# A change to a kernel

A Trainium2 kernel in raw Bass. Each change is traced through the code before it is run; then its result is given, and at the end why.

## The inputs

From the reference program:

~~~python
D_MODEL = 1024
BATCH = 1
SEQ = 256
DEPTH = 1
DEC_BATCH = 1
DEC_SEQ = 32
PAST_LEN = 128
CHUNK = 64
D_MIX = D_MODEL
HGRN_WIDTH = D_MIX // 2
HGRN_KDIM = 128
HGRN_HEADS = HGRN_WIDTH // HGRN_KDIM
HGRN_VDIM = HGRN_WIDTH // HGRN_HEADS
CONV_CH = D_MIX - HGRN_WIDTH
CONV_WIDTH = 31
IN_COLS = 4 * HGRN_WIDTH + 2 * CONV_CH
N_EXPERTS = 32
TOP_K = 4
D_FF = D_MODEL
SWIGLU_LIMIT = 7.0
SWIGLU_ALPHA = 1.702
PLE_DIM = 256
MOE_BLOCK = 128
EPS = 1e-6
kernel_name = 'hybrid_hgrn2_conformer_moe_stream_step'
_drawn_inputs = setup_inputs
def setup_inputs(seed: int = 0) -> dict:
    key = jax.random.key(seed)
    ks = jax.random.split(key, 32)
    f32 = jnp.float32
    def nrm(k, shape, scale):
        return jax.random.normal(k, shape, f32) * scale
    def gain(k, shape):
        return 1.0 + nrm(k, shape, 0.05)
    return {
        'x_prompt': nrm(ks[0], (BATCH, SEQ, D_MODEL), 1.0),
        'x_sample': nrm(ks[1], (DEC_BATCH, DEC_SEQ, D_MODEL), 1.0),
        'state_hgrn': nrm(ks[2], (DEPTH, DEC_BATCH, HGRN_HEADS, HGRN_KDIM, HGRN_VDIM), 0.5),
        'cache_conv': nrm(ks[3], (DEPTH, DEC_BATCH, CONV_WIDTH - 1, CONV_CH), 0.5),
        'p_prompt': nrm(ks[4], (DEPTH, BATCH, SEQ, PLE_DIM), 1.0),
        'p_sample': nrm(ks[5], (DEPTH, DEC_BATCH, DEC_SEQ, PLE_DIM), 1.0),
        'norm_mix': gain(ks[6], (DEPTH, D_MODEL)),
        'w_in': nrm(ks[7], (DEPTH, D_MODEL, IN_COLS), D_MODEL ** -0.5),
        'hgrn_lb_logits': nrm(ks[8], (DEPTH + 1, HGRN_WIDTH), 0.5),
        'hgrn_norm': gain(ks[9], (DEPTH, HGRN_WIDTH)),
        'conv_w': nrm(ks[10], (DEPTH, CONV_WIDTH, CONV_CH), CONV_WIDTH ** -0.5),
        'conv_b': nrm(ks[11], (DEPTH, CONV_CH), 0.01),
        'conv_ln_g': gain(ks[12], (DEPTH, CONV_CH)),
        'conv_ln_b': nrm(ks[13], (DEPTH, CONV_CH), 0.01),
        'w_out': nrm(ks[14], (DEPTH, D_MIX, D_MODEL), D_MIX ** -0.5),
        'norm_ffn': gain(ks[15], (DEPTH, D_MODEL)),
        'w_router': nrm(ks[16], (DEPTH, D_MODEL, N_EXPERTS), D_MODEL ** -0.5),
        'b_router': nrm(ks[17], (DEPTH, N_EXPERTS), 0.01),
        'w_gate_up': nrm(ks[18], (DEPTH, N_EXPERTS, D_MODEL, 2 * D_FF), D_MODEL ** -0.5),
        'b_gate_up': nrm(ks[19], (DEPTH, N_EXPERTS, 2 * D_FF), 0.01),
        'w_down': nrm(ks[20], (DEPTH, N_EXPERTS, D_FF, D_MODEL), D_FF ** -0.5),
        'b_down': nrm(ks[21], (DEPTH, N_EXPERTS, D_MODEL), 0.01),
        'w_ple': nrm(ks[22], (DEPTH, PLE_DIM, D_MODEL), PLE_DIM ** -0.5),
        'norm_ple': gain(ks[23], (DEPTH, D_MODEL)),
        'w_ple_gate': nrm(ks[24], (DEPTH, D_MODEL, D_MODEL), D_MODEL ** -0.5),
        'norm_final': gain(ks[25], (D_MODEL,)),
    }
def setup_inputs(seed=0):
    import zlib
    import numpy as np
    out = dict(_drawn_inputs(seed))
    spreads = {}
    factors = {'b_gate_up': 8.0, 'b_down': 8.0, 'norm_ple': 7.537}
    for name, (base, spread) in spreads.items():
        noise = np.random.default_rng([zlib.crc32(name.encode()), seed]).standard_normal(out[name].shape)
        drawn = base * np.exp(spread * noise) if base else spread * noise
        out[name] = __import__('jax').numpy.asarray(drawn.astype(out[name].dtype))
    for name, factor in factors.items():
        out[name] = (out[name] * factor).astype(out[name].dtype)
    return out
~~~

## The kernel

This version passes the check below. Parts that the changes do not touch are left out, as marked.

~~~python
from contextlib import ExitStack
import numpy as np
import concourse.bass as bass
from concourse import mybir
ALU = mybir.AluOpType
ACT = mybir.ActivationFunctionType
F32 = mybir.dt.float32
BF16 = mybir.dt.bfloat16
I32 = mybir.dt.int32
U32 = mybir.dt.uint32
AX = mybir.AxisListType.X
P = 128
D = 1024
DC = D // P
NB = 3
SEQ, DEC = 256, 32
T = SEQ + DEC
ROWS = [P, P, DEC]
H, KD = 4, 128
W = H * KD
CW = 31
PAD = CW - 1
UP = PAD + SEQ + PAD + DEC
# ... lines 24 to 28 left out
E = 32
# ... lines 30 to 34 left out
MORE = SEQ * TOPK // SLOTS + DEC * TOPK // SLOTS
# ... lines 36 to 45 left out
C_ID, C_TRI, C_ONE, C_IOTA, C_MASK, C_EYE, C_OVER = 0, 128, 256, 384, 448, 640, 674
# ... lines 47 to 71 left out
    def link(self, ins):
        self.engine.wait_ge(self.semaphore, self.inc(ins))
def convolve(V, own, chunks, taps, U, out, par, done, ready):
    for w in taps:
        for cc in chunks:
# ... lines 77 to 85 left out
            else:
                V.scalar_tensor_tensor(out=out[:, cc, 0:SEQ], in0=U[:, cc, w:w + SEQ], scalar=tap,
                                       in1=out[:, cc, 0:SEQ], op0=ALU.mult, op1=ALU.add)
                ins = V.scalar_tensor_tensor(out=out[:, cc, SEQ:T], in0=U[:, cc, w + CV - DEC:w + CV],
                                             scalar=tap, in1=out[:, cc, CV - DEC:CV], op0=ALU.mult, op1=ALU.add)
# ... lines 91 to 94 left out
def program(nc, a, o):
    with ExitStack() as ctx:
        def sb(name, cols, dt=F32):
            return ctx.enter_context(nc.sbuf_tensor(name, [P, cols], dt))
        def sem(name):
            return ctx.enter_context(nc.semaphore(name))
        ps = ctx.enter_context(nc.psum_tensor("ps", [P, 8, 512], F32))
        ring = sb("ring", RING * UNIT)
        cst = sb("cst", C_END)
        par = sb("par", R_XG + DC)
# ... lines 105 to 111 stand in the diff
        pT = sb("pT", 2 * T)
        def cs(at, n, rows=P):
            return cst[0:rows, at:at + n]
        ident, tri, ones = cs(C_ID, P), cs(C_TRI, P), cs(C_ONE, P)
# ... lines 116 to 120 left out
        def blocks(x, b=NB):
            return x.rearrange("p (b n) -> p b n", b=b)
        lbt, oml, lb_m, lb_e = sm(H), sm(H), sm(H), sm(2 * H)
        dec = blocks(sm(H * NCH), H)
        ss, rstd, rs4, brow = sm(NB), sm(NB), sm(1), sm(E)
        hss, hrs = sm(NB * H), sm(NB * H)
        lg, top, topf = blocks(sm(NB * E)), blocks(sm(NB * 8)), blocks(sm(NB * 8))
        topi = blocks(sm(NB * 8).bitcast(U32))
        wts, wsum, ntop = blocks(sm(NB * TOPK)), sm(NB), sm(NB)
        msk4 = sm(4 * E)
        msk, gat, htmp = blocks(msk4[:, 0:NB * E]), blocks(sm(NB * E)), blocks(sm(NB * E))
        posm = blocks(sm(NB * (E + 2)))
        cnt, pmax, over = sm(E), sm(PAIRS), sm(OVER * PAIRS)
        lst, lblk, lcode = sm(LIST), sm(LIST), sm(LIST)
        cur, curg, curw = blocks(sm(NB * 2)), blocks(sm(NB * 2)), blocks(sm(NB * 2))
        ARENA = 15248
        arena = sb("arena", ARENA)
        at = [0]
        def ar(n):
            at[0] += n
            assert at[0] <= ARENA, at[0]
            return arena[:, at[0] - n:at[0]]
# ... lines 143 to 146 left out
        U = blocks(U_flat, H)
        cacc = blocks(ar(H * CV), H)
        Qd, Kd = ar(H * T), ar(H * T)
        KdT_flat = ar(NB * W)
        KdT = blocks(KdT_flat)
        St = [ar(W), ar(W)]
        So = ar(W)
        lev = ar(H * T)
        tails = Kd[0:PAD, 0:2 * W]
        par_rows = cacc[:, 0, 0:2 * P]
        gain_rows = cacc[0:4, 1, 0:2 * P]
        crow = Kd[0:PAD, 0:W]
        A_Q = DC * T
        A_CONV = A_Q + 3 * H * T + H * UP
        A_QD = A_CONV + H * CV
        A_ST = A_QD + 2 * H * T + NB * W
# ... lines 163 to 169 stand in the diff
        ple3, X2 = blocks(ple[:, :]), blocks(acc[:, :])
        lq, lk = xs[:, 0:H * T], xs[:, H * T:2 * H * T]
        og = blocks(arena[:, A_Q:A_Q + NB * W])
        osq = blocks(arena[:, A_Q + NB * W:A_Q + 2 * NB * W])
        pr = blocks(xs[:, 2 * H * T:2 * H * T + NB * 256])
# ... lines 175 to 186 stand in the diff
        def ex(n):
# ... lines 188 to 211 stand in the diff
        def by_token(at, n, t):
            return par[:, at:at + n].unsqueeze(2).broadcast_to([P, n, t])
        S = {n: sem(n) for n in (
            "cst_in", "x_in0", "x_in1", "x_in2", "par_in", "w_in_head", "aux_in", "p_in", "raw_in",
# ... lines 216 to 218 left out
            "proj_mm", "ubsig_ready", "u_ready", "f_sig", "q_ready", "v_ready", "gsig_ready", "g_ready",
            "f_ready", "lnf_ready", "c_ready", "ec_ready", "ed_ready", "edx_ready", "qd_ready", "kd_ready",
            "lev_neg", "lev_exp", "lev_q", "lev_k", "lev_mm", "lev_done", "kdt_mm", "kdt_ready",
            "um_mm", "st_ready", "o_mm", "osq_ready", "gated", "hvar", "hsqrt", "mixa_ready", "mixa_mm", "mixa_copied",
# ... lines 223 to 234 stand in the diff
        S["pl_ready"] = [sem(f"pl_ready{i}") for i in range(6)]
        full = [sem(f"ring_full{i}") for i in range(RING)]
        def slot(u):
            return ring[:, (u % RING) * UNIT:(u % RING + 1) * UNIT]
# ... lines 239 to 249 left out
        def _(sp):
            for b in range(NB):
                src, r = ROW_OF[b]
                sp.dma_start(X2[0:ROWS[b], b, :], src[0, r:r + ROWS[b], :]).then_inc(S[f"x_in{b}"], 16)
# ... lines 254 to 264 left out
            def w_in(u, lo, hi, done):
                sp.dma_start(slot(u).rearrange("p (c n) -> p c n", c=DC)[:, :, lo:hi],
                             a["w_in"][0, :, GROUPS[u] * W + lo:GROUPS[u] * W + hi].rearrange(
                                 "(c p) n -> p c n", p=P)).then_inc(done, 16)
            w_in(0, 0, W // 2, S["w_in_head"])
            for r in range(3):
                sp.dma_start(braw[r * E:(r + 1) * E, :], a["b_gate_up"][0]).then_inc(S["raw_in"], 16)
            w_in(0, W // 2, W, full[0])
            for u in range(1, 6):
                w_in(u, 0, W, full[u])
            for n in range(2):
                u = 6 + n
                sp.wait_ge(S["proj_mm"], PROJ_DONE[u - RING])
                sp.dma_start(slot(u).rearrange("p (c n) -> p c n", c=DC),
                             a["w_out"][0, :, n * W:(n + 1) * W].rearrange("(c p) n -> p c n", p=P)
                             ).then_inc(full[u % RING], 16)
            sp.wait_ge(S["proj_mm"], PROJ_DONE[2])
            sp.dma_start(slot(8)[:, 0:2 * D].rearrange("p (c n) -> p c n", c=2),
# ... lines 283 to 305 left out
            sp.wait_ge(S["table_ready"], 1)
# ... lines 307 to 315 left out
            sp.dma_start(slot(LEAD)[:, 0:(DC - EARLY) * W].rearrange("p (c n) -> p c n", n=W),
                         a["w_ple_gate"][0, EARLY * P:D, W:2 * W].rearrange("(c p) n -> p c n", p=P)
                         ).then_inc(full[LEAD % RING], 16)
            sp.wait_ge(S["gath_mm"], steps * 2 + 2)
            sp.dma_start(nfin, a["norm_final"].rearrange("(o n) -> o n", o=1).broadcast_to([P, D])
                         ).then_inc(S["nfin_in"], 16)
            for b in range(NB):
                sp.wait_ge(S[f"y_ready{b}"], 1)
                dst = outs["yp"][0, b * P:(b + 1) * P, :] if b < 2 else outs["ys"][0]
                sp.dma_start(dst, sg[0:ROWS[b], b, :]).then_inc(S["out_done"], 16)
            sp.wait_ge(S["out_done"], 16 * 7)
        @block.tensor
        def _(pe):
            mm, tr = nc.tensor.matmul, nc.tensor.transpose
# ... lines 330 to 470 left out
            def turn_outputs(b):
                n = ROWS[b]
                pe.wait_ge(S["mixa_ready"], b + 1)
                for c in range(4):
                    t = tr(ps[:, O_BANK[b], c * n:(c + 1) * n], og[0:n, b, c * P:(c + 1) * P], cs(C_ID, n, n))
# ... lines 476 to 479 left out
            for s_, lo in enumerate((PAD + SEQ - PAD, UP - PAD)):
                for cc in range(H):
                    t = tr(ps[0:PAD, 3 + s_, cc * P:(cc + 1) * P], U[:, cc, lo:lo + PAD], ident)
# ... lines 483 to 495 left out
            for cc in range(H):
                t = mm(ps[:, 3, 0:T], ones, cacc[:, cc, 0:T], start=(cc == 0), stop=(cc == H - 1))
# ... lines 498 to 501 left out
            for cc in range(H):
                t = mm(ps[:, 4, 0:T], ones, csq[:, cc, :], start=(cc == 0), stop=(cc == H - 1))
# ... lines 504 to 507 left out
            wple = slot(8)[:, 0:2 * D].rearrange("p (c n) -> p c n", c=2)
            pTc = pT[:, :].rearrange("p (c t) -> p c t", c=2)
            def per_layer(i):
                n, b = divmod(i, NB)
                row_block(pTc, wple[:, :, n * W:(n + 1) * W], b, PL_BANK[i], range(2), 1).then_inc(S["pl_mm"], 1)
# ... lines 513 to 517 left out
            def turn_rows(b):
                n = ROWS[b]
                pe.wait_ge(S["x2_ready"], 2 * b + 2)
                for c in range(DC):
                    t = tr(ps[:, TB[b][c // 4], (c % 4) * n:(c % 4 + 1) * n],
# ... lines 523 to 525 left out
            def router(b):
                n = ROWS[b]
                pe.wait_ge(S["x2_lo"], b + 1)
                pe.wait_ge(S["x2_hi"], b + 1)
                for k in range(DC):
                    t = mm(ps[0:n, 3, b * E:(b + 1) * E], hT[:, k, b * P:b * P + n], wr[:, k * E:(k + 1) * E],
# ... lines 532 to 547 left out
            pe.wait_ge(S["wr_ready"], 1)
# ... lines 549 to 553 left out
            pe.wait_ge(S["msk_ready"], 1)
            mm(ps[:, 0, 0:4 * E], tri, msk4, start=True, stop=False, skip_group_check=True)
            for b2 in range(NB):
                t = mm(ps[:, 0, (b2 + 1) * E:4 * E].rearrange("p (b e) -> p b e", e=E), ones,
                       msk[:, b2, :].unsqueeze(1).broadcast_to([P, NB - b2, E]),
                       start=False, stop=(b2 == NB - 1), skip_group_check=True)
            t.then_inc(S["pos_mm"], 1)
            per_layer(5)
# ... lines 562 to 585 stand in the diff
            for b in range(NB):
                t = tr(ps[0:E, 6, b * P:b * P + ROWS[b]], gat[0:ROWS[b], b, :], cs(C_ID, ROWS[b], ROWS[b]))
            t.then_inc(S["gT_mm"], 1)
            pe.wait_ge(S["bd_in"], 16)
            pe.wait_ge(S["bias_ready"], 1)
            def combine(j, b):
# ... lines 592 to 594 left out
                for n in range(2):
                    if b:
                        pe.wait_ge(S["comb_add"], j * 5 + (n + 1))
                    mm(ps[:, QQ + n, :], gw[:, b * P:(b + 1) * P],
                       ybuf[:, n * 512:(n + 1) * 512], start=True, stop=True).then_inc(S["comb_mm"], 1)
            def combine_sample(j):
                pe.wait_ge(S["comb_add"], j * 5 + 4)
                for n in range(2):
                    for q in range(4):
                        t = mm(ps[q * DEC:(q + 1) * DEC, QQ + 1, n * P:(n + 1) * P], gw[:, SEQ:T],
                               ybuf[:, n * 512 + q * P:n * 512 + (q + 1) * P], start=True, stop=True,
                               tile_position=(0, q * DEC), skip_group_check=True)
                t.then_inc(S["comb_mm"], 1)
            def step(j):
                pe.wait_ge(S["oneh_ready"], j + 1)
                pe.wait_ge(S["xt_ev"], j * 2 + 2)
                for e in range(2):
                    for g in range(2):
                        for h in range(2):
                            lo = g * D + h * 512
                            mm(ps[h * 64:h * 64 + 64, G + 2 * e + g, :], oneh[0:96, e * 64:e * 64 + 64],
                               biasb[0:96, lo:lo + 512], start=True, stop=False,
                               tile_position=(0, h * 64), skip_group_check=True)
# ... lines 618 to 620 left out
                def gate_up(k):
# ... lines 622 to 624 left out
                    for c in range(2):
                        for g in range(2):
                            for h in range(2):
                                lo = g * D + h * 512
                                t = mm(ps[h * 64:h * 64 + 64, G + 2 * e + g, :],
                                       xT[:, 2 * kk + c, e * 64:e * 64 + 64], w[:, c, lo:lo + 512],
                                       start=False, stop=(kk == 3 and c == 1),
                                       tile_position=(0, h * 64), skip_group_check=True)
                    t.then_inc(S["unit_done"], 1)
                def turn_hidden(e):
                    pe.wait_ge(S["hid_ready"], j * 2 + e + 1)
                    for r in range(4):
                        t = tr(ps[:, QQ + e, r * P:(r + 1) * P],
                               ubuf[:, 512 * e + r:512 * e + r + 509:4], ident)
                    t.then_inc(S["hidt_mm"], 1)
                def down(k):
# ... lines 641 to 643 left out
                    for c in range(4):
                        for n in range(2):
                            t = mm(ps[n * 64:n * 64 + 64, PP + e, :],
                                   hidT[:, 4 * e + c, half * 64:half * 64 + 64], w[:, c, n * 512:(n + 1) * 512],
                                   start=(half == 0 and c == 0), stop=(half == 1 and c == 3),
                                   tile_position=(0, n * 64), skip_group_check=True)
                    t.then_inc(S["unit_done"], 1)
                gate_up(0)
                gate_up(1)
                pe.wait_ge(S["y_ev"], j * 2 + 2)
                gather(j + 1)
# ... lines 655 to 661 stand in the diff
                combine_sample(j)
                gate_up(6)
                turn_hidden(0)
                gate_up(7)
                pe.wait_ge(S["selg_ready"], j + 1)
                pe.wait_ge(S["comb_add"], j * 5 + 5)
                for b in range(NB):
                    t = tr(ps[:, QQ + 1, b * P:b * P + ROWS[b]], selg[0:ROWS[b], b, :],
                           cs(C_ID, ROWS[b], ROWS[b]))
                t.then_inc(S["gw_mm"], 1)
                pe.wait_ge(S["xt_ev"], j * 2 + 4)
# ... lines 673 to 682 left out
            pe.wait_ge(S["table_ready"], 1)
# ... lines 684 to 690 left out
            for i in range(6):
                b, n = i // 2, i % 2
                if b < 2:
                    t = mm(ps[:, i, :], gw[:, b * P:(b + 1) * P], ybuf[:, n * W:(n + 1) * W], start=True, stop=True)
                else:
                    for q in range(4):
                        t = mm(ps[q * DEC:(q + 1) * DEC, i, 0:P], gw[:, SEQ:T],
                               ybuf[:, n * W + q * P:n * W + (q + 1) * P], start=True, stop=True,
                               tile_position=(0, q * DEC))
                t.then_inc(S["comb_mm"], 1)
            for b in range(NB):
                n = ROWS[b]
                if b < 2:
                    pe.wait_ge(S["comb_add"], steps * 5 + (2, 6)[b])
                for c in range(DC):
                    t = tr(ps[:, T3_BANK[2 * b + c // 4], (c % 4) * n:(c % 4 + 1) * n],
# ... lines 707 to 710 left out
            late = slot(LEAD)[:, 0:(DC - EARLY) * W].rearrange("p (c n) -> p c n", n=W)
# ... lines 712 to 720 left out
        def _(act):
            fn, copy = nc.scalar.activation, nc.scalar.copy
            act.dma_start(crow, a["cache_conv"][0, 0]).then_inc(S["aux_in"], 16)
            act.dma_start(Ss.rearrange("p (h v) -> p h v", h=H),
                          a["state_hgrn"][0, 0].rearrange("h k v -> k h v")).then_inc(S["aux_in"], 16)
            act.dma_start(brow, a["b_router"].broadcast_to([P, E])).then_inc(S["aux_in"], 16)
            for b in range(NB):
                src = a["p_prompt"][0, 0, b * P:(b + 1) * P, :] if b < 2 else a["p_sample"][0, 0]
                act.dma_start(pr[0:ROWS[b], b, :], src).then_inc(S["p_in"], 16)
# ... lines 730 to 736 left out
            def gate_chunks(dst, lo, hi, col):
                act.dma_start(dst[:, lo:hi, :], a["w_ple_gate"][0, lo * P:hi * P, col:col + W].rearrange(
                    "(c p) n -> p c n", p=P)).then_inc(S["gate_in"], 16)
            for b in range(NB):
                act.wait_ge(S[f"x_in{b}"], 16)
                if b == 2:
                    act.wait_ge(S["zero_ready"], 1)
# ... lines 744 to 750 left out
            def rows_out(write, bank, b, n=0):
                if b < 2:
                    return write(slice(0, P), slice(n * W, (n + 1) * W), ps[:, bank, :])
                for q in range(4):
                    ins = write(slice(0, DEC), slice(n * W + q * P, n * W + (q + 1) * P),
                                ps[q * DEC:(q + 1) * DEC, bank, 0:P])
# ... lines 757 to 761 left out
            copy(pT[:, 0:T], ps[:, 1, 0:T])
            copy(pT[:, T:2 * T], ps[:, 2, 0:T])
            copy(U[:, :, PAD + SEQ:PAD + SEQ + PAD],
# ... lines 765 to 778 left out
            for cc in range(H):
                act.wait_ge(S["proj_mm"], 4 + cc + 1)
                copy(h4(qf)[:, cc, :], ps[:, ROUND[(4 + cc) % 6], 0:T]).then_inc(S["q_ready"], 1)
# ... lines 782 to 784 left out
            for b in range(NB):
# ... lines 786 to 788 left out
                copy(KdT[0:ROWS[b], b, :], ps[0:ROWS[b], 1 + b % 2, :]).then_inc(S["kdt_ready"], 1)
            for b in range(NB):
                act.wait_ge(S["proj_mm"], 16 + b + 1)
                rows_out(lambda rows, cols, x: copy(v[rows, b, cols], x), ROUND[(16 + b) % 6], b
                         ).then_inc(S["v_ready"], 1)
            for b in range(NB):
                act.wait_ge(S["proj_mm"], 19 + b + 1)
                rows_out(lambda rows, cols, x: fn(g[rows, b, cols], x, ACT.Sigmoid), ROUND[(19 + b) % 6], b
                         ).then_inc(S["gsig_ready"], 1)
            for b in range(NB):
                act.wait_ge(S["o_mm"], min(4 * b + 4, NCH))
                n = ROWS[b]
                copy(og[0:n, b, :], ps[0:n, O_BANK[b], :])
                for h in range(H):
                    hs = slice(h * KD, (h + 1) * KD)
# ... lines 804 to 809 left out
            for s_ in range(2):
                copy(tails[:, s_ * W:(s_ + 1) * W], ps[0:PAD, 3 + s_, :]).then_inc(S["tail_ready"], 1)
# ... lines 812 to 819 left out
            act.dma_start(outs["cp"][0, 0], tails[:, 0:W]).then_inc(S["out_done"], 16)
            act.dma_start(outs["cs"][0, 0], tails[:, W:2 * W]).then_inc(S["out_done"], 16)
            act.wait_ge(S["mixa_mm"], NB)
            gate_chunks(gate0, FREE, DC, 0)
            gate_chunks(gate1, 0, 3, W)
# ... lines 825 to 827 left out
            def per_layer(i):
                n, b = divmod(i, NB)
                act.wait_ge(S["pl_mm"], i + 1)
                rows_out(lambda rows, cols, x: copy(ple3[rows, b, cols], x), PL_BANK[i], b, n
# ... lines 832 to 835 left out
                act.wait_ge(S["cn_ready"], cc + 1)
                fn(csq[:, cc, :], cacc[:, cc, 0:T], ACT.Sigmoid).then_inc(S["csig_ready"], 1)
            act.wait_ge(S["mixc_ready"], H)
# ... lines 839 to 862 stand in the diff
                copy(hT[:, 4:8, b * P:b * P + n], ps[:, ((3, 4), (1, 2), (5, 6))[b][1], 0:4 * n].rearrange(
                    "p (c t) -> p c t", c=4)).then_inc(S["x2_hi"], 1)
            def square_of(b):
                act.wait_ge(S["x2_ready"], 2 * b + 2)
# ... lines 867 to 908 stand in the diff
                    fn(sgm[:, cols], gbuf[:, cols], ACT.Sigmoid, scale=ALPHA).then_inc(S["sig_ready"], 1)
                    act.wait_ge(S["hidt_mm"], j * 2 + (n + 1))
                    copy(hidT[:, 4 * n:4 * n + 4, :],
                         ps[:, 6 + n, :].rearrange("p (c s) -> p c s", c=4)).then_inc(S["hidt_ev"], 1)
                for e in range(2):
                    act.wait_ge(S["unit_done"], j * PER + 10 + 2 * e)
                    rows = slice(e * 64, e * 64 + 64)
                    copy(ybuf[rows, 0:512], ps[0:64, 4 + e, :])
                    copy(ybuf[rows, 512:D], ps[64:P, 4 + e, :]).then_inc(S["y_ev"], 1)
            with act.Fori(0, PAIRS) as j:
                step(j)
            act.wait_ge(S["table_ready"], 1)
# ... lines 921 to 930 left out
            def gate_rows(b):
                for n in range(2):
                    act.wait_ge(S["pg_mm"], 2 * b + n + 1)
                    bank = PG_BANK[2 * b + n]
                    if b < 2:
                        ins = fn(sg[:, b, n * W:(n + 1) * W], ps[:, bank, :], ACT.Sigmoid, scale=rstd[:, b:b + 1])
                    else:
                        for q in range(4):
                            rows = slice(q * DEC, (q + 1) * DEC)
                            ins = fn(sg[0:DEC, b, n * W + q * P:n * W + (q + 1) * P], ps[rows, bank, 0:P],
# ... lines 941 to 959 left out
        def _(pool):
# ... lines 961 to 963 left out
            for n in range(2):
                cols = slice(n * D, (n + 1) * D)
                raw = braw[:, cols]
                link(nc.gpsimd.tensor_copy(biasb[0:96, cols], raw))
                link(nc.gpsimd.tensor_tensor(bres, raw, biasb[0:96, cols], ALU.subtract))
                link(nc.gpsimd.tensor_copy(biasb[E:2 * E, cols], bres[E:2 * E, :]))
                link(nc.gpsimd.tensor_copy(biasb[2 * E:3 * E, cols], bres[2 * E:3 * E, :]))
                link(nc.gpsimd.tensor_tensor(bres[2 * E:3 * E, :], bres[2 * E:3 * E, :], biasb[2 * E:3 * E, cols],
                                             ALU.subtract))
                last = nc.gpsimd.tensor_copy(biasb[2 * E:3 * E, cols], bres[2 * E:3 * E, :])
                if n == 0:
                    link(last)
                else:
                    last.then_inc(S["bias_ready"], 1)
            for l in range(1, NLEV):
                pool.wait_ge(S["lev_exp"], l)
                if l == 1:
                    pool.wait_ge(S["bias_ready"], 1)
                else:
# ... lines 983 to 995 stand in the diff
            own = Own(dve, S["dve"])
            link = own.link
            def zero_rest(x):
                V.memset(x[DEC:64], 0.0)
                return V.memset(x[64:P], 0.0)
            zero_rest(X2[:, 2, :]).then_inc(S["zero_ready"], 1)
            V.memset(hss, 0.0)
            V.memset(msk4[:, NB * E:4 * E], 0.0)
            def mean(n, b):
                dve.wait_ge(S["sq"], NB * n + b + 1)
                V.tensor_scalar(rstd[:, b:b + 1], ss[:, b:b + 1], 1.0 / D, EPS, ALU.mult, ALU.add
# ... lines 1007 to 1023 left out
            V.tensor_tensor(blocks(lb_e, 2), blocks(pcol(R_LB, 2 * H), 2),
                            lb_m.unsqueeze(1).broadcast_to([P, 2, H]), ALU.subtract).then_inc(S["lb_sub"], 1)
            def columns_with_gain(dst, b, done, ready, banks, gain):
                for n in range(2):
                    t = ROWS[b]
# ... lines 1029 to 1053 left out
            V.tensor_tensor(lev.rearrange("p (i t) -> p i t", t=CH),
                            by_chunk[:, :, CH - 1:CH].broadcast_to([P, H * NCH, CH]), by_chunk, ALU.subtract
                            ).then_inc(S["ed_ready"], 1)
            def exponents(l):
# ... lines 1058 to 1064 left out
                middle = c[:, :, m - 1:m].broadcast_to([P, H * T // (2 * m), m])
                V.tensor_tensor(e[:, :, 0:m], middle, c[:, :, 0:m], ALU.subtract)
                V.tensor_tensor(e[:, :, m:2 * m], c[:, :, m:2 * m], middle, ALU.subtract
                                ).then_inc(S["lev_neg"], 1)
            def level_q(l):
# ... lines 1070 to 1072 left out
                else:
                    dve.wait_ge(S["bias_ready"], 1)
                V.tensor_tensor(lq, qf, lev, ALU.mult).then_inc(S["lev_q"], 1)
            def masked(l):
# ... lines 1077 to 1081 left out
                for lo, n, rows in ((0, 2, P), (2, 1, DEC)):
                    dst = (score if l == 0 else stmp)[0:rows, lo:lo + n]
                    ins = V.tensor_tensor(dst, raw[0:rows, lo:lo + n],
# ... lines 1085 to 1120 left out
            def state(i):
# ... lines 1122 to 1125 left out
                if i == 0:
                    dve.wait_ge(S["bias_ready"], 1)
# ... lines 1128 to 1147 left out
            def gated(b):
                n = ROWS[b]
# ... lines 1150 to 1154 left out
            def over_root(b):
                n = ROWS[b]
# ... lines 1157 to 1163 left out
            def outputs_gain(b):
                n = ROWS[b]
# ... lines 1166 to 1191 left out
            V.tensor_tensor(wrc, wrc, by_token(R_FFN, DC, E), ALU.mult).then_inc(S["wr_ready"], 1)
            dve.wait_ge(S["out_done"], 64)
            V.memset(gw[E:2 * E, :], 0.0)
            V.memset(gw[2 * E:P, :], 0.0).then_inc(S["gw_zero"], 1)
# ... lines 1196 to 1200 left out
            link(V.scalar_tensor_tensor(out=cv, in0=ps[:, 3, 0:T].unsqueeze(1).broadcast_to([P, H, T]),
                                        scalar=-1.0 / W, in1=cv, op0=ALU.mult, op1=ALU.add))
# ... lines 1203 to 1206 left out
            V.tensor_scalar(croot, ps[:, 4, 0:T], 1.0 / W, EPS, ALU.mult, ALU.add).then_inc(S["cvar"], 1)
# ... lines 1208 to 1215 left out
            for q in range(4):
                ins = V.tensor_copy(ple3[0:DEC, 2, q * P:(q + 1) * P], ps[q * DEC:(q + 1) * DEC, 3, 0:P])
            ins.then_inc(S["pl_ready"][2], 1)
            dve.wait_ge(S["pl_mm"], 4)
            V.tensor_copy(ple3[:, 0, W:2 * W], ps[:, 4, :]).then_inc(S["pl_ready"][3], 1)
# ... lines 1221 to 1224 left out
            def residual(b):
                for n in range(2):
                    bank = X_BANK[b][n]
                    dve.wait_ge(S["out_mm"], 2 * b + n + 1)
                    if b < 2:
                        x = X2[:, b, n * W:(n + 1) * W]
                        ins = V.tensor_tensor(x, ps[:, bank, :], x, ALU.add)
                    else:
                        for q in range(4):
                            x = X2[0:DEC, b, n * W + q * P:n * W + (q + 1) * P]
                            ins = V.tensor_tensor(x, ps[q * DEC:(q + 1) * DEC, bank, 0:P], x, ALU.add)
                    ins.then_inc(S["x2_ready"], 1)
            def normalise(b):
                invert(1, b)
                V.tensor_scalar(xn2[:, b, :], X2[:, b, :], rstd[:, b:b + 1], None, ALU.mult
                                ).then_inc(S["xn2_ready"], 1)
            def tokens_lo(b):
                n = ROWS[b]
                dve.wait_ge(S["xt2_mm"], 2 * b + 1)
# ... lines 1244 to 1260 stand in the diff
            tokens_lo(1)
# ... lines 1262 to 1268 stand in the diff
                n = ROWS[b]
                ins = V.scalar_tensor_tensor(out=lg[0:n, b, :], in0=ps[0:n, 3, b * E:(b + 1) * E],
                                             scalar=rstd[0:n, b:b + 1], in1=brow[0:n, :],
                                             op0=ALU.mult, op1=ALU.add)
# ... lines 1273 to 1280 left out
            link(V.tensor_copy(topf, topi))
            chosen = selg.rearrange("p b (k e) -> p b k e", k=TOPK)
            link(V.tensor_tensor(chosen, cs(C_IOTA, E).unsqueeze(1).unsqueeze(1).broadcast_to([P, NB, TOPK, E]),
# ... lines 1284 to 1296 stand in the diff
                return x.rearrange("p b e -> p (b e)").unsqueeze(2).broadcast_to([P, NB * 2, SLOTS])
            def columns_of(pair2, x):
                return x[:, :, bass.ds(pair2, 2)]
            def place(out, pair2, offset):
                if offset is None:
                    return V.tensor_copy(out, columns_of(pair2, posm))
                return V.tensor_scalar(out, columns_of(pair2, posm), offset, None, ALU.subtract)
            FIRST = 0
            def select(j, pair2, offset):
                if pair2 is not FIRST:
# ... lines 1307 to 1313 stand in the diff
                              eye[0:96, bass.ds(pair2, 2)].unsqueeze(2).broadcast_to([96, 2, SLOTS])
                              ).then_inc(S["oneh_ready"], 1)
            def weigh(j, pair2, offset):
# ... lines 1317 to 1319 left out
                sel = selg.rearrange("p b (e s) -> p (b e) s", e=2)
                V.tensor_tensor(sel, iota_s, per_slot(curg), ALU.is_equal).then_inc(S["selg_cur"], 1)
                dve.wait_ge(S["selg_cur"], j * 2 + 2)
                V.tensor_tensor(sel, sel, per_slot(curw), ALU.mult).then_inc(S["selg_ready"], 1)
# ... lines 1324 to 1330 stand in the diff
                ins.then_inc(S["xt_ev"], 1)
            select(0, FIRST, None)
            select_bias(0, 0)
            dve.wait_ge(S["wexp"], NB)
# ... lines 1335 to 1338 left out
            zero_rest(gat[:, 2, :]).then_inc(S["gat_ready"], 1)
# ... lines 1340 to 1361 left out
            V.tensor_scalar(tbl[:, 1:1 + LIST], lcode, 2.0, None, ALU.mult).then_inc(S["table_ready"], 1)
            dve.wait_ge(S["pl_mm"], 6)
            link(V.memset(xdec, 0.0))
            dve.wait_ge(S["table_ready"], 1)
            first = dve.value_load(tbl[0:1, 1:2], min_val=0, max_val=E - 2)
            place(posm[:, :, E:E + 2], first, lblk[:, 0:1])
            link(V.tensor_copy(eye[0:96, E:E + 2], eye[0:96, bass.ds(first, 2)]))
            def step(j, this, following):
# ... lines 1370 to 1374 left out
                halves = [slice(e * 512, (e + 1) * 512) for e in range(2)]
                def clamp(e):
                    cols = halves[e]
                    V.tensor_scalar(gbuf[:, cols], ps[:, 2 * e, :], LIMIT, None, ALU.min
                                    ).then_inc(S["gate_ready"], 1)
                    V.tensor_scalar(ubuf[:, cols], ps[:, 2 * e + 1, :], LIMIT, -LIMIT, ALU.min, ALU.max
                                    ).then_inc(S["up_ready"], 1)
                def swish(n):
                    cols = halves[n]
                    dve.wait_ge(S["sig_ready"], j * 2 + (n + 1))
                    V.tensor_tensor(gbuf[:, cols], gbuf[:, cols], sgm[:, cols], ALU.mult).then_inc(S["gs_ready"], 1)
                def hidden(n):
                    cols = halves[n]
                    dve.wait_ge(S["gs_ready"], j * 2 + (n + 1))
                    dve.wait_ge(S["up_ready"], j * 2 + (n + 1))
                    V.scalar_tensor_tensor(out=ubuf[:, cols], in0=ubuf[:, cols], scalar=1.0, in1=gbuf[:, cols],
                                           op0=ALU.add, op1=ALU.mult).then_inc(S["hid_ready"], 1)
# ... lines 1392 to 1402 left out
                V.tensor_copy(gw, ps[:, 7, 0:T]).then_inc(S["gw_ev"], 1)
# ... lines 1404 to 1423 left out
            for i in range(6):
                b, n = i // 2, i % 2
                x = X2[0:ROWS[b], b, n * 512:(n + 1) * 512]
# ... lines 1427 to 1443 left out
            for b in range(NB):
                rows = slice(0, ROWS[b])
                for n in range(2):
                    cols = slice(n * 512, (n + 1) * 512)
# ... lines 1448 to 1489 left out
~~~

## The check

Each version is built for the chip and then run in the instruction-level simulator with its race detector on. The run must end, and the outputs must be finite and agree with the reference within bounds. A version can fail by a data race, a semaphore race, a deadlock, NaN or inf, wrong values, a read of memory that it has not written, or a refusal by the build. The simulator fills memory that was never written with NaN and refuses most reads of bytes that still belong to an earlier tile.

## Change 1, to the kernel above

~~~diff
--- before.py
+++ after.py
@@ -105,7 +105,7 @@
         acc = sb("acc", NB * D)
         ple = sb("ple", NB * D)
         xs = sb("xs", 2 * 3 * D // 2)
-        xs_s = sb("xs_s", D // 2)
+        sam = sb("sam", D // 2)
         bias = sb("bias", D)
         small = sb("small", SMALL)
         tbl = sb("tbl", 32, I32)
@@ -163,7 +163,8 @@
         junk1 = arena[:, A_QD:A_QD + D]
         reset = KdT_flat[:, 0:H * T]
         csq = blocks(U_flat[:, 0:H * T], H)
-        Ss = xs_s[:, 0:W]
+        Ss = sam[:, 0:W]
+        sel = blocks(sam[:, 0:NB * P])
         ubs = KdT_flat[:, 0:H * T]
         xn = blocks(ple[:, :])
         v, g = blocks(ple[:, 0:NB * W]), blocks(ple[:, NB * W:2 * NB * W])
@@ -175,12 +176,11 @@
         score = xs[:, 2 * H * T:2 * H * T + NB * H * CH].rearrange("p (b h t) -> p b h t", b=NB, h=H)
         stmp = xs[:, 2 * H * T + NB * H * CH:3072].rearrange("p (b h t) -> p b h t", b=NB, h=H)
         croot = xs[:, 2016:2016 + T]
-        xn2 = blocks(arena[:, A_CONV + 2 * D:A_CONV + 5 * D])
-        junk2 = arena[:, A_CONV + 5 * D:A_CONV + 6 * D]
+        xn2 = blocks(xs[:, 0:NB * D])
+        junk2 = arena[:, A_CONV:A_CONV + D]
         wr = arena[:, A_QD:A_QD + DC * E]
         braw = xs[0:96, 0:2 * D]
         bres = arena[0:96, A_ST:A_ST + D]
-        mtmp = arena[0:DEC, A_CONV:A_CONV + D // 2].bitcast(BF16)
         def h4(x):
             return blocks(x, H)
         at2 = [A_CONV]
@@ -188,24 +188,21 @@
             at2[0] += n
             assert at2[0] <= ARENA, at2[0]
             return arena[:, at2[0] - n:at2[0]]
-        gath = ex(D)
         xT = blocks(ex(D), DC)
+        gw = ex(T)
+        selg = blocks(ex(NB * P))
+        oneh = ex(P // 2).bitcast(BF16)
+        ex(D - T - NB * P - P // 2)
         gbuf, sgm, ubuf = ex(D), ex(D), ex(D)
         xdec = pT[:, 0:2 * P]
         hidT = blocks(ex(D), DC)
         ybuf = ex(D)
-        gw = ex(T)
-        selg = blocks(ex(NB * P))
-        selb = blocks(ex(NB * P // 2).bitcast(BF16))
-        oneh = ex(P // 2).bitcast(BF16)
         eye = cst[:, C_EYE:C_EYE + E + 2]
         gate0 = blocks(arena[:, 0:DC * W], DC)
         h3T = blocks(arena[:, A_CONV:A_CONV + DC * T], DC)
         sg = blocks(arena[:, A_CONV + DC * T:A_CONV + DC * T + NB * D])
         gate1 = blocks(arena[:, DC * W:DC * W + EARLY * W], EARLY)
         junk3, nfin = xs[:, 0:D], xs[:, D:2 * D]
-        xsb = xs[:, :].bitcast(BF16).rearrange("p (b k n) -> p b k n", b=2, k=3)
-        xssb = xs_s[:, :].bitcast(BF16)
         biasb = bias[:, :].bitcast(BF16)
         def pcol(at, n):
             return par[:, at:at + n]
@@ -223,12 +220,10 @@
             "conv_ready", "mean_mm", "csq_ready", "var_mm", "cvar",
             "csqrt", "cn_ready", "csig_ready", "mixc_ready", "tail_mm", "tail_ready",
             "out_mm", "x2_ready", "pl_mm", "xn2_ready", "xt2_mm", "lg_mm", "top_ready",
-            "wexp", "msk_ready", "gat_ready", "pos_mm", "table_ready", "xs_h", "xs_rh", "xs_rh_s", "xs_m",
-            "xs_rm", "xs_rm_s", "xs_l", "gT_mm", "wr_ready", "x2_lo", "x2_hi", "bias_ready", "zero_ready",
+            "wexp", "msk_ready", "gat_ready", "pos_mm", "table_ready", "gT_mm", "wr_ready", "x2_lo", "x2_hi", "bias_ready", "zero_ready",
             "gw_zero",
             "unit_done", "oneh_ready", "sel_cur", "sel_ready", "selg_cur", "selg_ready",
-            "gath_mm", "gath_ev",
-            "xt3_mm", "xt_ev", "gate_ready", "sig_ready", "up_ready", "gs_ready", "hid_ready", "hidt_mm",
+            "gath_mm", "xt_ev", "gate_ready", "sig_ready", "up_ready", "gs_ready", "hid_ready", "hidt_mm",
             "hidt_ev", "y_ev", "gw_mm", "gw_ev", "comb_mm", "comb_add",
             "rs4_ready", "x3t_mm", "h3_ready", "pg_mm", "pg_sig", "x4_ready", "y_ready0", "y_ready1", "y_ready2",
             "y_scaled", "last_rstd", "out_done")}
@@ -562,24 +557,16 @@
             G, PP, QQ = 0, 4, 6
             def gather(j):
                 pe.wait_ge(S["sel_ready"], j + 1)
-                for n in range(2):
-                    cols = slice(n * 512, (n + 1) * 512)
-                    for b in range(2):
-                        for k in range(3):
-                            mm(ps[:, PP + n, :], selb[:, b, :], xsb[:, b, k, cols],
-                               start=(b == 0 and k == 0), stop=False)
-                    mm(ps[:, PP + n, :], selb[0:96, 2, :], xssb[0:96, cols],
-                       start=False, stop=True).then_inc(S["gath_mm"], 1)
-            def turn_tokens(j):
-                for n in range(2):
-                    pe.wait_ge(S["gath_ev"], j * 2 + (n + 1))
-                    for c in range(4 * n, 4 * n + 4):
-                        lo = 256 * (c // 2) + c % 2
-                        t = tr(ps[:, PP + n, (c % 4) * P:(c % 4 + 1) * P], gath[:, lo:lo + 255:2], ident)
-                    t.then_inc(S["xt3_mm"], 1)
-            pe.wait_ge(S["xs_l"], NB)
+                for c in range(DC):
+                    lo = 256 * (c // 2) + c % 2
+                    for b in range(NB):
+                        t = mm(ps[:, PP + c // 4, (c % 4) * P:(c % 4 + 1) * P],
+                               xn2[0:ROWS[b], b, lo:lo + 255:2], sel[0:ROWS[b], b, :],
+                               start=(b == 0), stop=(b == NB - 1), skip_group_check=True)
+                    if c % 4 == 3:
+                        t.then_inc(S["gath_mm"], 1)
+            pe.wait_ge(S["xn2_ready"], NB)
             gather(0)
-            turn_tokens(0)
             pe.wait_ge(S["gat_ready"], 1)
             pe.wait_ge(S["pl_ready"][4], 1)
             pe.wait_ge(S["pl_ready"][5], 1)
@@ -655,7 +642,6 @@
                 gate_up(2)
                 combine(j, 0)
                 gate_up(3)
-                turn_tokens(j + 1)
                 gate_up(4)
                 combine(j, 1)
                 gate_up(5)
@@ -839,24 +825,6 @@
             gate_chunks(gate1, 3, EARLY, W)
             act.wait_ge(S["out_done"], 64)
             act.dma_start(ybuf[0:E, :], a["b_down"][0]).then_inc(S["bd_in"], 16)
-            def high(b):
-                act.wait_ge(S["xn2_ready"], b + 1)
-                if b < 2:
-                    copy(xsb[:, b, 0, :], xn2[:, b, :]).then_inc(S["xs_h"], 1)
-                else:
-                    copy(xssb[0:DEC, :], xn2[0:DEC, b, :]).then_inc(S["xs_h"], 1)
-            def middle(b):
-                act.wait_ge(*((S["xs_rh"], b + 1) if b < 2 else (S["xs_rh_s"], 1)))
-                if b < 2:
-                    copy(xsb[:, b, 1, :], xn2[:, b, :]).then_inc(S["xs_m"], 1)
-                else:
-                    copy(mtmp, xn2[0:DEC, b, :]).then_inc(S["xs_m"], 1)
-            def low(b):
-                act.wait_ge(*((S["xs_rm"], b + 1) if b < 2 else (S["xs_rm_s"], 1)))
-                if b < 2:
-                    copy(xsb[:, b, 2, :], xn2[:, b, :]).then_inc(S["xs_l"], 1)
-                else:
-                    copy(xssb[2 * DEC:3 * DEC, :], xn2[0:DEC, b, :]).then_inc(S["xs_l"], 1)
             def tokens_hi(b):
                 n = ROWS[b]
                 act.wait_ge(S["xt2_mm"], 2 * b + 2)
@@ -867,42 +835,25 @@
                 square(1, b, junk2)
             square_of(0)
             root(1, 0)
-            high(0)
-            middle(0)
             tokens_hi(0)
             square_of(1)
-            low(0)
             square_of(2)
             root(1, 1)
             tokens_hi(1)
             tokens_hi(2)
             root(1, 2)
-            high(1)
-            high(2)
-            middle(1)
-            middle(2)
-            act.wait_ge(S["xs_m"], NB)
-            copy(xssb[DEC:2 * DEC, :], mtmp)
-            low(1)
-            low(2)
             act.wait_ge(S["top_ready"], 1)
             for b in range(NB):
                 fn(wts[:, b, :], top[:, b, 0:TOPK], ACT.Exp, bias=ntop[:, b:b + 1],
                    accum_out=wsum[:, b:b + 1]).then_inc(S["wexp"], 1)
-            def copy_gathered(j):
-                for n in range(2):
-                    act.wait_ge(S["gath_mm"], j * 2 + (n + 1))
-                    copy(gath[:, n * 512:(n + 1) * 512], ps[:, 4 + n, :]).then_inc(S["gath_ev"], 1)
             per_layer(4)
             per_layer(5)
             act.wait_ge(S["lg_mm"], NB)
             gate_chunks(gate0, 0, FREE, 0)
-            copy_gathered(0)
             act.wait_ge(S["gT_mm"], 1)
             act.wait_ge(S["gw_zero"], 1)
             copy(gw[0:E, :], ps[0:E, 6, 0:T]).then_inc(S["gw_ev"], 1)
             def step(j):
-                copy_gathered(j + 1)
                 for n in range(2):
                     act.wait_ge(S["gate_ready"], j * 2 + (n + 1))
                     cols = slice(n * 512, (n + 1) * 512)
@@ -983,13 +934,6 @@
                     pool.wait_ge(S["lev_mm"], l)
                     pool.wait_ge(S["lev_k"], l - 1)
                 nc.gpsimd.tensor_tensor(lk, kf, lev, ALU.mult).then_inc(S["lev_k"], 1)
-            G = nc.gpsimd
-            rest = xn2[0:DEC, 2, :]
-            pool.wait_ge(S["xs_h"], NB)
-            G.tensor_tensor(rest, rest, xssb[0:DEC, :], ALU.subtract).then_inc(S["xs_rh_s"], 1)
-            pool.wait_ge(S["xs_rh_s"], 1)
-            pool.wait_ge(S["xs_m"], NB)
-            G.tensor_tensor(rest, rest, mtmp, ALU.subtract).then_inc(S["xs_rm_s"], 1)
         @block.vector
         def _(dve):
             V = nc.vector
@@ -1244,17 +1188,11 @@
                 V.tensor_copy(hT[:, 0:4, b * P:b * P + n],
                               ps[:, (3, 1, 5)[b], 0:4 * n].rearrange("p (c t) -> p c t", c=4)
                               ).then_inc(S["x2_lo"], 1)
-            def remainder(b, k):
-                dve.wait_ge(S[("xs_h", "xs_m")[k]], b + 1)
-                V.tensor_tensor(xn2[:, b, :], xn2[:, b, :], xsb[:, b, k, :], ALU.subtract
-                                ).then_inc(S[("xs_rh", "xs_rm")[k]], 1)
             residual(0)
             mean(1, 0)
             normalise(0)
-            remainder(0, 0)
             residual(1)
             tokens_lo(0)
-            remainder(0, 1)
             residual(2)
             mean(1, 1)
             mean(1, 2)
@@ -1262,7 +1200,6 @@
             tokens_lo(2)
             normalise(1)
             normalise(2)
-            remainder(1, 0)
             zero_rest(lg[:, 2, :])
             dve.wait_ge(S["lg_mm"], NB)
             for b in range(NB):
@@ -1284,13 +1221,10 @@
                                  topf[:, :, 0:TOPK].unsqueeze(3).broadcast_to([P, NB, TOPK, E]), ALU.is_equal))
             link(V.tensor_reduce(msk, chosen.rearrange("p b k e -> p b e k"), AX, ALU.add))
             zero_rest(msk[:, 2, :]).then_inc(S["msk_ready"], 1)
-            remainder(1, 1)
             dve.wait_ge(S["pos_mm"], 1)
             link(V.scalar_tensor_tensor(out=htmp, in0=ps[:, 0, 0:NB * E].rearrange("p (b e) -> p b e", b=NB),
                                         scalar=1.0, in1=msk, op0=ALU.add, op1=ALU.mult))
             link(V.tensor_scalar(posm[:, :, 0:E], htmp, -1.0, None, ALU.add))
-            V.tensor_copy(posm[DEC:2 * DEC, 2, 0:E], posm[0:DEC, 2, 0:E])
-            link(V.tensor_copy(posm[2 * DEC:3 * DEC, 2, 0:E], posm[0:DEC, 2, 0:E]))
             link(V.tensor_copy(cnt, ps[:, 0, NB * E:NB * E + E]))
             iota_s = cs(C_IOTA, SLOTS).unsqueeze(1).broadcast_to([P, NB * 2, SLOTS])
             def per_slot(x):
@@ -1307,7 +1241,7 @@
                     dve.wait_ge(S["gath_mm"], j * 2)
                 place(cur, pair2, offset).then_inc(S["sel_cur"], 1)
                 dve.wait_ge(S["sel_cur"], j + 1)
-                V.tensor_tensor(selb.rearrange("p b (e s) -> p (b e) s", e=2), iota_s, per_slot(cur),
+                V.tensor_tensor(sel.rearrange("p b (e s) -> p (b e) s", e=2), iota_s, per_slot(cur),
                                 ALU.is_equal).then_inc(S["sel_ready"], 1)
             def select_bias(j, pair2):
                 V.tensor_copy(oneh[0:96, :].rearrange("p (e s) -> p e s", e=2),
@@ -1324,7 +1258,7 @@
             def tokens_out(j, e):
                 slots = slice(e * 64, e * 64 + 64)
                 for n in range(2):
-                    dve.wait_ge(S["xt3_mm"], j * 2 + (n + 1))
+                    dve.wait_ge(S["gath_mm"], j * 2 + (n + 1))
                     ins = V.tensor_tensor(xT[:, 4 * n:4 * n + 4, slots],
                                           ps[:, 4 + n, :].rearrange("p (c s) -> p c s", c=4)[:, :, slots],
                                           by_token(R_XG + 4 * n, 4, 64), ALU.mult)
~~~

### Trace

1. The hunks, in diff order.
- `xs_s` becomes `sam`, 512 columns; `Ss` and the new fp32 `sel` (3×128 = 384 columns) both view it.
- `xn2` moves from the arena to `xs[:, 0:3072]`. `junk2` moves to `arena[:, A_CONV:A_CONV + D]`. `mtmp` goes.
- The `ex` block is reordered: `gath` and `selb` go; `gw`, `selg` and `oneh` move up behind `xT`, followed by padding. `xsb` and `xssb` go.
- The semaphores `xs_*`, `gath_ev` and `xt3_mm` go.
- PE `gather` now multiplies fp32 `xn2` by `sel` into banks 4 and 5, already transposed. `turn_tokens` goes.
- ACT loses `high`, `middle`, `low` and `copy_gathered`. Pool loses its remainder code.
- DVE loses `remainder` and the `posm` copies. `select` writes `sel`, and `tokens_out` waits on `gath_mm`.

2. Addresses first. T = 288, H = 4, UP = 30+256+30+32 = 348. A_Q = 8·288 = 2304. A_CONV = 2304 + 3·4·288 + 4·348 = 2304 + 3456 + 1392 = 7152. CV comes from the taps: taken at w = 0, `U[:, cc, w + CV - DEC:w + CV]` must begin at the sample cache, column PAD+SEQ = 286, so CV = 318. Then A_QD = 7152 + 1272 = 8424 and A_ST = 8424 + 2304 + 1536 = 12264. After `St`, `So` and `lev` the total is 14952, under 15248.

3. Overlay. New: `xT` 7152–8176; `gw` 8176–8464; `selg` 8464–8848; `oneh` 8848–8912; padding of 1024−288−384−64 = 288 columns to 9200; `gbuf`, `sgm`, `ubuf` 9200–12272; `hidT` to 13296; `ybuf` to 14320. Old: `gw` stood at 7152 + 7·1024 = 14320–14608, inside `lev`. The later buffers keep their addresses and space suffices. The one mover with an early writer is `gw`.

4. Who writes `gw` first? On DVE: `dve.wait_ge(S["out_done"], 64)`, `V.memset(gw[E:2 * E, :], 0.0)`, `V.memset(gw[2 * E:P, :], 0.0).then_inc(S["gw_zero"], 1)`. The diff leaves these in place. They stand after the `wr_ready` multiply and before the convolution's layer norm, `link(V.scalar_tensor_tensor(out=cv, in0=ps[:, 3, 0:T]...`.

5. Does something live hold 8176–8464 at that moment? `cacc` occupies 7152–8424. Its chunk 3 starts at 7152 + 3·318 = 8106, and tokens 0..287 occupy 8106–8394. The memset covers 8176–8394 of that, namely tokens 70..287 on partitions 32..127. PE reads it: `mm(ps[:, 3, 0:T], ones, cacc[:, cc, 0:T], ...)` for cc = 3. ACT later reads `cacc[:, cc, 0:T]` for the sigmoid. The convolution output is therefore needed well beyond the memset.

6. Does the wait on `out_done` order the memset behind PE's read? Its value of 64 means four output DMAs. The printed ones before that point are the two cache copies from `tails`, whose source is PE's tail transposes into banks 3 and 4. Those transposes precede the mean matmuls on PE, so the DMAs can land with the means unissued or in flight. Passing the wait says nothing about `mean_mm`. Lines 1196 to 1200 come after the memset, and a wait there would not protect it. The definition of `cv` and some DVE lines are left out, but the mean in bank 3 subtracted at 1/W identifies `cv` as the convolution data. The accesses are unordered on the printed lines, and even one fixed order would zero data that the variance and sigmoid still need.

7. A second occupant: `wr = arena[:, A_QD:A_QD + DC * E]` is 8424–8680. `gw` reaches 8464, so 8424–8464 is shared: router chunk k = 0 entirely, and eight columns of k = 1. The line just before, `V.tensor_tensor(wrc, wrc, by_token(R_FFN, DC, E), ALU.mult).then_inc(S["wr_ready"], 1)`, fills what looks like this region; the definition of `wrc` is left out. The memset follows on the same queue with no printed wait for `wr_ready`. The Trainium skill warns that DVE's drain between operations is not a data-visibility fence. PE's `router` reads `wr[:, k * E:(k + 1) * E]` afterwards, so these weights become zero on 96 partitions and the logits change. In the old layout neither overlap existed.

8. `junk2` at 7152–8176 also lies on `cacc`. ACT's `square_of(0)` waits `x2_ready` ≥ 2, meaning that only block 0's output product is finished. Whether PE still reads mixer columns from `cacc` for blocks 1 and 2 lies in left-out lines. This stays undecided.

9. `xn2` over `xs`: could older users (`lq`, `lk`, `score`, `croot`, `braw`) still be live at `normalise(0)`? `residual(0)` precedes it and waits `out_mm` ≥ 2, behind the mixer's products. The `nfin` DMA into `xs[:, D:2 * D]` waits `gath_mm` ≥ `steps * 2 + 2`, the full count of steps+1 gathers. Closed by `sp.wait_ge(S["gath_mm"], steps * 2 + 2)`.

10. Banks 4 and 5 in `gather`: each 128-column region accumulates its three blocks before the next one starts. A start clears the bank's bits, not its data, and finished regions are not added to again. Block 0 overwrites and blocks 1 and 2 add. K is 128, 128, 32 with matching partition ranges, all fp32. The `xn2` step of 2, `lo:lo + 255:2`, gives 128 columns, as the old transposes did. Legal and correct.

11. `sel` reuse: `select(j)` waits `gath_mm` ≥ 2j before rewriting, so gather j−1 has read it. `tokens_out` waits `j * 2 + (n + 1)`: for j = 0 these are 1 and 2, matching the increments at c = 3 and 7. `weigh` assigns its own local `sel`, so the outer name survives. PE gathers again after `y_ev`, and its other waits remain.

12. Forecast. The gather rewrite itself holds up. The displaced `gw` memset lands on live convolution output and router weights. PE's read of `cacc` chunk 3 and DVE's memset have no printed ordering, and the race detector should meet that first. Wrong values would follow if a hidden line ordered them.

Verdict before the run: it fails with a data race (chance of passing: 5 in 100).

### Result

The version failed with a data race.

~~~text
RaceCondition: Single-core race (core 0)
WRITE(arena) without proper synchronization with prior op READ(arena) which is PE instruction #622, but this WRITE is only synchronized with PE instructions through #610.
Prior Instruction I-1070 :  PE Matmult out=[dt.float32@ps_set+1536:[[4096, 128], [1, 288]]] in=[dt.float32@arena_set+8106:[[15248, 128], [1, 288]], dt.float32@cst_set+256:[[738, 128], [1, 128]]] start_tensor_calc=False stop_tensor_calc=True tile_size=(128, 128) tile_position=(0, 0)  update:S[mean_mm]++1
Current Instruction I-2802 : DVE Memset wait:S[out_done]>=64 out=[dt.float32@arena_set+496112:[[15248, 32], [1, 288]]] mode=Const constant=0 
~~~

## Trying a fix

Steps 5 and 6: the WRITE, DVE's 288-column memset of `gw`, is synchronized only through PE #610; the READ, #622, is the `mean_mm` product over `arena` column 8106. A repair must place `gw` off `cacc` and `wr` (step 7). `junk2`, step 8's open overlap, moves too.

~~~diff
--- before.py
+++ after.py
@@ -178,5 +178,5 @@
         croot = xs[:, 2016:2016 + T]
         xn2 = blocks(xs[:, 0:NB * D])
-        junk2 = arena[:, A_CONV:A_CONV + D]
+        junk2 = arena[:, A_CONV + 5 * D:A_CONV + 6 * D]
         wr = arena[:, A_QD:A_QD + DC * E]
         braw = xs[0:96, 0:2 * D]
@@ -190,5 +190,5 @@
             return arena[:, at2[0] - n:at2[0]]
         xT = blocks(ex(D), DC)
-        gw = ex(T)
+        ex(T)
         selg = blocks(ex(NB * P))
         oneh = ex(P // 2).bitcast(BF16)
@@ -198,4 +198,5 @@
         hidT = blocks(ex(D), DC)
         ybuf = ex(D)
+        gw = ex(T)
         eye = cst[:, C_EYE:C_EYE + E + 2]
         gate0 = blocks(arena[:, 0:DC * W], DC)
~~~

`gw` takes 14320 to 14608, its address in the version that passed, clear of `cacc` and `wr`; the total stays below 15248 and no other buffer of the `ex` block moves. `junk2` takes 12272 to 13296, used later by `hidT`, so its overlap with `cacc` is gone. Both early writers keep the waits they had there. The remaining risk is a fault that the first one hid: a left-out wait tied to the removed copies, or an old reader of `xs` or `sam`. Chance of passing: 87 in 100.

The patched version passed the check.

By their addresses both memsets of `gw` now lie off `cacc` and `wr`, and the run shows no race with the waits they already had; the patched version was not run on a chip. The word "must" in the try is too strong: the memsets could instead have been placed behind the last reads of `cacc` and `wr`, before ACT's first copy into `gw`, but no run tried that. The `gw` hunk cures the fault and adds no order. It gives up the packing of `gw` behind `xT`. The `junk2` hunk takes back one line of the change for an overlap that step 8 left open, and no run tested it alone.

## Why change 1 failed

The rule, from the message, is that a write needs synchronisation with another engine's earlier read of the same bytes. Before the change none was needed here: `gw` lay at 14320 to 14607, away from the convolution output, so a memset held back only by `out_done` could not meet PE's mean products.

A chip would be harmed too. The memset precedes the subtraction into `cv` on DVE, so if `cv` is the convolution data in `cacc` (its definition is left out), even a favourable order erases values that the variance and the sigmoid still need.

The trace in hindsight. Steps 4 to 6 decided it: the writer, the address overlap and the weak `out_done` wait. Step 3 is wrong that `gw` is the one mover with an early writer: `selg` moved too, and DVE first writes it as `chosen`, before the steps, where 8464 to 8679 lies on `wr`. That write stands behind `dve.wait_ge(S["lg_mm"], NB)`, so it comes after the router's products. Step 2's derived CV = 318 is confirmed by the message's 8106. Step 6 took `cv` for the convolution data although its definition is left out; the reported read of `arena` confirms only the `cacc` address. Step 7's second overlap, 8424 to 8463 with `wr`, was not reported, and what `wrc` covers is left out; the patched version lacks it because `gw` begins at 14320. Step 8 left `junk2` over `cacc` open: the first run stopped at another race, and the patched version has `junk2` elsewhere. The placement of `xn2` in `xs`, weighed in step 9, and the new gather of steps 10 and 11 passed in the patched version.

To carry over. When a change reorders buffers carved from a shared arena, recompute each moved buffer's columns and check its earliest writer, such as a zeroing memset far from the main use, against whatever is still live there.
